# A change to a kernel

A Trainium2 kernel in Tile. Each change is traced through the code before it is run; then its result is given, and at the end why.

## The inputs

From the reference program:

~~~python
D_MODEL = 2048
BATCH = 1
SEQ = 512
DEPTH = 1
GMLP_WIDTH = 1024
GMLP_GROUPS = 8
GMLP_GROUP_DIM = GMLP_WIDTH // GMLP_GROUPS
CHUNK = 128
ATTN_HEADS = 8
HEAD_DIM = 128
ATTN_WIDTH = ATTN_HEADS * HEAD_DIM
Q_LORA_RANK = 512
IDX_HEADS = 16
IDX_HEAD_DIM = 64
IDX_ROPE_DIM = 32
INDEX_TOPK = 256
QUERY_BLOCK = 128
ROPE_THETA = 10000.0
FFN_HIDDEN = -(-8 * D_MODEL // (3 * 256)) * 256
N_MOD = 6
NORM_EPS = 1e-6
COL_UV = 0
COL_QLAT = COL_UV + 2 * GMLP_WIDTH
COL_K = COL_QLAT + Q_LORA_RANK
COL_V = COL_K + ATTN_WIDTH
COL_KIDX = COL_V + ATTN_WIDTH
COL_IDXW = COL_KIDX + IDX_HEAD_DIM
COL_GATE = COL_IDXW + IDX_HEADS
IN_COLS = COL_GATE + 2 * D_MODEL
kernel_name = "hybrid_gmlp_dsa_gated_block"
_drawn_inputs = setup_inputs
def setup_inputs(seed: int = 0) -> dict:
    key = jax.random.key(seed)
    ks = iter(jax.random.split(key, 32))
    f32 = jnp.float32
    def nrm(shape, scale):
        return jax.random.normal(next(ks), shape, f32) * scale
    def gain(shape):
        return 1.0 + 0.1 * jax.random.normal(next(ks), shape, f32)
    L = DEPTH
    return {
        "x": nrm((BATCH, SEQ, D_MODEL), 1.0),
        "c": nrm((BATCH, D_MODEL), 1.0),
        "w_mod": nrm((L, D_MODEL, N_MOD * D_MODEL), 0.5 * D_MODEL ** -0.5),
        "b_mod": nrm((L, N_MOD * D_MODEL), 0.01),
        "g_pre_mix": gain((L, D_MODEL)),
        "g_post_mix": gain((L, D_MODEL)),
        "w_in": nrm((L, D_MODEL, IN_COLS), D_MODEL ** -0.5),
        "gmlp_ln_g": gain((L, GMLP_WIDTH)),
        "gmlp_ln_b": nrm((L, GMLP_WIDTH), 0.02),
        "gmlp_w_s": nrm((L, GMLP_GROUPS, CHUNK, CHUNK), CHUNK ** -0.5),
        "gmlp_b_s": gain((L, GMLP_GROUPS, CHUNK)),
        "q_lat_norm_g": gain((L, Q_LORA_RANK)),
        "w_q_up": nrm((L, Q_LORA_RANK, ATTN_WIDTH), Q_LORA_RANK ** -0.5),
        "w_qidx_up": nrm((L, Q_LORA_RANK, IDX_HEADS * IDX_HEAD_DIM), Q_LORA_RANK ** -0.5),
        "kidx_ln_g": gain((L, IDX_HEAD_DIM)),
        "kidx_ln_b": nrm((L, IDX_HEAD_DIM), 0.02),
        "w_proj_a": nrm((L, GMLP_WIDTH, D_MODEL), GMLP_WIDTH ** -0.5),
        "w_proj_b": nrm((L, ATTN_WIDTH, D_MODEL), ATTN_WIDTH ** -0.5),
        "w_out": nrm((L, D_MODEL, D_MODEL), D_MODEL ** -0.5),
        "g_pre_ffn": gain((L, D_MODEL)),
        "g_post_ffn": gain((L, D_MODEL)),
        "w_ffn_gate": nrm((L, D_MODEL, FFN_HIDDEN), D_MODEL ** -0.5),
        "w_ffn_up": nrm((L, D_MODEL, FFN_HIDDEN), D_MODEL ** -0.5),
        "w_ffn_down": nrm((L, FFN_HIDDEN, D_MODEL), FFN_HIDDEN ** -0.5),
    }
def setup_inputs(seed=0):
    import zlib
    import numpy as np
    out = dict(_drawn_inputs(seed))
    spreads = {}
    factors = {'b_mod': 3.15,
     'gmlp_ln_b': 21.95,
     'q_lat_norm_g': 2.831,
     'kidx_ln_g': 3.442,
     'kidx_ln_b': 8.0,
     'gmlp_ln_g': 2.705}
    for name, (base, spread) in spreads.items():
        noise = np.random.default_rng([zlib.crc32(name.encode()), seed]).standard_normal(out[name].shape)
        drawn = base * np.exp(spread * noise) if base else spread * noise
        out[name] = __import__('jax').numpy.asarray(drawn.astype(out[name].dtype))
    for name, factor in factors.items():
        out[name] = (out[name] * factor).astype(out[name].dtype)
    return out
~~~

## The kernel

This version passes the check below. Parts that the changes do not touch are left out, as marked.

~~~python
from contextlib import ExitStack
import numpy as np
import concourse.bass as bass
import concourse.tile as tile
from concourse import mybir
from concourse.masks import make_identity
F32 = mybir.dt.float32
F32R = mybir.dt.float32r
I32 = mybir.dt.int32
AF = mybir.ActivationFunctionType
ALU = mybir.AluOpType
AX = mybir.AxisListType
P = 128
S = 512
D = 2048
KD = D // P
FF = 5632
KF = FF // P
H = 8
HI = 16
HT = 256
EPS = 1e-6
FILL = -3.3e38
MARK = -3.4028e38
NEG = -1e30
DMA_AHEAD = 4
SPLIT_AHEAD = 2
FILL_UNITS = 4
KA = 6
PREP_RATE = 0.6
MODS_M = 12
EV_SLACK = 0.0
PE_SLACK = 0.3
V_GPM, V_GOM, V_GPF, V_GOF, V_QG, V_LG, V_LB, N_VEC = 0, 16, 32, 48, 64, 68, 76, 84
class Side:
    def __init__(self, name, gen):
        self.name, self.gen, self.hold, self.ready, self.done = name, gen, 0, 0.0, False
        self.kind, self.arg = "ev", 0.0
        self.advance()
    def advance(self):
        try:
            self.kind, self.arg = next(self.gen)
        except StopIteration:
            self.done = True
class Step:
    def __init__(self, src, mm, n=1024, dur=5.2, post=None, pre=None, cost=0.0):
        self.src, self.mm, self.n, self.dur, self.post, self.pre, self.cost = src, mm, n, dur, post, pre, cost
def build(tc, a, out):
    nc = tc.nc
    with ExitStack() as ctx:
        ctx.enter_context(tc.manual_schedule())
        body(ctx, tc, nc, a, out)
def body(ctx, tc, nc, a, out):
    PSUM = bass.MemoryType.PSUM
    sy, gq = nc.sync, nc.gpsimd
    def tt(o, x, y, op):
        nc.vector.tensor_tensor(out=o, in0=x, in1=y, op=op)
    def ts(o, x, s1, op0, s2=None, op1=None):
        kw = {} if op1 is None else {"op1": op1}
        nc.vector.tensor_scalar(out=o, in0=x, scalar1=s1, scalar2=s2, op0=op0, **kw)
    def stt(o, x, s, y, op0, op1, **kw):
        nc.vector.scalar_tensor_tensor(out=o, in0=x, scalar=s, in1=y, op0=op0, op1=op1, **kw)
    def act(o, x, f, **kw):
        nc.scalar.activation(o, x, f, **kw)
    def f32(t):
        return t.bitcast(F32)
    def split(src, h, l):
        nc.scalar.copy(h, src)
        tt(l, src, f32(h), ALU.subtract)
    def pool(name, side="left", **kw):
        return tc.alloc_tile_pool(name=name, bufs=1, side=side, **kw)
    const = ctx.enter_context(tc.tile_pool(name="const", bufs=1))
    wp = ctx.enter_context(tc.tile_pool(name="wp", bufs=1))
    pp = ctx.enter_context(tc.tile_pool(name="pp", bufs=1, space=PSUM))
    drp = ctx.enter_context(tc.tile_pool(name="drp", bufs=1, space=bass.MemoryType.DRAM))
    def ps_mm(name="ps"):
        return pp.tile([P, 512], F32, name=name, tag="mm", bufs=4)
    def ps_aux(name="pa"):
        return pp.tile([P, 512], F32, name=name, tag="aux", bufs=4)
    def banks(name):
        return [ps_mm(name) if i < 4 else ps_aux(name) for i in range(8)]
    plan = []
    side = []
    loaded, parts = {}, {}
    now = {"pe": 0.0, "ve": 0.0}
    def start(name, gen):
        side.append(Side(name, gen))
        side[-1].ready = max(now["ve"], now["pe"]) + 1.0
        side.sort(key=lambda s: s.name in ("mods", "index"))
    def drain(*names):
        for s in list(side):
            while s.name in names and not s.done:
                if s.kind == "ev":
                    now["ve"] += s.arg
                if s.kind == "pe":
                    s.hold = s.arg[1] if isinstance(s.arg, tuple) else s.arg
                if s.kind == "wait":
                    for o in side:
                        if o is not s and not o.done:
                            now["ve"] += o.arg if o.kind == "ev" else 0.0
                            o.hold = o.arg[1] if isinstance(o.arg, tuple) else o.hold
                            o.advance()
                s.advance()
        side[:] = [s for s in side if not s.done]
    def load(i):
        if i < len(plan) and i not in loaded:
            st = plan[i]
            raw = wp.tile([P, 1024], F32, name="wraw", tag="wraw", bufs=3)
            sy.dma_start(raw[:, :st.n], st.src)
            loaded[i] = raw
    def divide(i):
        if i < len(plan) and i not in parts:
            st, raw = plan[i], loaded[i]
            h = wp.tile([P, 1024], F32R, name="wh", tag="wh", bufs=3)
            l = wp.tile([P, 1024], F32R, name="wl", tag="wl", bufs=3)
            split(raw[:, :st.n], h[:, :st.n], l[:, :st.n])
            parts[i] = (h, l)
# ... lines 118 to 155 left out
    def mm3(ps, wh, wl, xh, xl, first, last):
        nc.tensor.matmul(ps, wl, xh, start=first, stop=False)
        nc.tensor.matmul(ps, wh, xh, start=False, stop=False)
        nc.tensor.matmul(ps, wh, xl, start=False, stop=last)
    def nat3(ps, xh, xl, wh, wl, first, last):
        nc.tensor.matmul(ps, xl, wh, start=first, stop=False)
        nc.tensor.matmul(ps, xh, wh, start=False, stop=False)
        nc.tensor.matmul(ps, xh, wl, start=False, stop=last)
    ident = const.tile([P, P], F32, name="ident")
    make_identity(nc, ident)
    ones = const.tile([P, P], F32, name="ones")
    nc.vector.memset(ones, 1.0)
    eps = const.tile([P, 1], F32, name="eps")
    nc.vector.memset(eps, EPS)
    vec = const.tile([P, N_VEC], F32, name="vec")
    bmod = const.tile([P, 96], F32, name="bmod")
    macc = const.tile([P, 2, 96], F32, name="macc")
    mod = const.tile([P, 96], F32, name="mod")
    gsm = const.tile([P, KD], F32, name="gsm")
    gsf = const.tile([P, KD], F32, name="gsf")
    gg = const.tile([P, 32], F32, name="gg")
    q_d = drp.tile([H, P, S], F32, name="q_d")
    k_d = drp.tile([H, P, S], F32, name="k_d")
    kn_d = drp.tile([8, P, 512], F32, name="kn_d")
    v_d = drp.tile([H, P, 4, P], F32, name="v_d")
    qi_d = drp.tile([3, 4, P, 512], F32R, name="qi_d")
    x1_d = drp.tile([4, P, D], F32, name="x1_d")
    gg_d = drp.tile([32, P], F32, name="gg_d")
    xpool = pool("xpool")
    Xh = xpool.tile([P, 2, KD, HT], F32R, name="Xh")
    Xl = xpool.tile([P, 2, KD, HT], F32R, name="Xl")
    def two(t):
        return t.rearrange("p (a t) -> p a t", a=2)
    def xm(t, k):
        return t[:, :, k, :]
    def xs(t, k, tok):
        return t[:, tok // 2, k, (tok % 2) * P:(tok % 2) * P + P]
    def rstd_cols(acc, nt):
        pc = ps_aux("pc")
        for t in range(nt):
            nc.tensor.matmul(pc[:, t:t + 1], acc[:, t * P:(t + 1) * P], ones[:, 0:1], start=True, stop=True)
        return pc
    def rstd_of(pc, nt, n, pl):
        r = pl.tile([P, 4], F32, name="rs", tag="rs", bufs=1)
        act(r[:, :nt], pc[:, :nt], AF.Sqrt, bias=eps[:, 0:1], scale=1.0 / n)
        nc.vector.reciprocal(out=r[:, :nt], in_=r[:, :nt])
        return r
    def row_of(r, nt):
        pb = ps_aux("pb")
        for t in range(nt):
            nc.tensor.matmul(pb[:, t * P:(t + 1) * P], r[:, t:t + 1].to_broadcast([P, P]), ident, start=True, stop=True)
        return pb
    def rstd_row(acc, nt, n, pl):
        return row_of(rstd_of(rstd_cols(acc, nt), nt, n, pl), nt)
    class Mods:
        def __init__(self, name, side_, queue, bufs):
            self.pool, self.queue, self.bufs = pool(name, side_), queue, bufs
            self.cb = self.pool.tile([P, D], F32, name="cb")
            self.raw = {}
        def load(self, i):
            self.raw[i] = []
            for hf in range(2):
                w = self.pool.tile([P, 1024], F32, name="modw", tag="modw", bufs=self.bufs)
                self.queue.dma_start(w, a["w_mod"][i, :, hf * 1024:(hf + 1) * 1024])
                self.raw[i].append(w)
        def half(self, i, hf):
            w = self.raw[i][hf]
            stt(w, w, 1.0, self.cb[:, hf * 1024:(hf + 1) * 1024], ALU.mult, ALU.mult, accum_out=macc[:, hf, i:i + 1])
        def end(self, i):
            stt(mod[:, i:i + 1], macc[:, 0, i:i + 1], macc[:, 1, i:i + 1], bmod[:, i:i + 1], ALU.add, ALU.add)
        def gen(self, rows, cost=2.0):
            rows = list(rows)
            if rows:
                self.load(rows[0])
            for n, i in enumerate(rows):
                for hf in range(2):
                    yield "ev", cost
                    self.half(i, hf)
                self.end(i)
                if n + 1 < len(rows):
                    self.load(rows[n + 1])
    gp = pool("gp", "right")
    vg = gp.tile([P, 4, 1024], F32, name="vg")
    u = gp.tile([P, 8, S], F32, name="u")
    mods = Mods("mp", "left", sy, 4)
    stp = pool("stp")
    xt = [stp.tile([P, 4, S], F32, name=f"xt{g}") for g in range(4)]
# ... lines 243 to 250 left out
    def xk(k):
        return xt[k // 4][:, k % 4, :]
    xac = stp.tile([P, S], F32, name="xac")
    for k in range(KD):
        if k == 0:
            act(xac, xk(0), AF.Square)
        else:
            sq = stp.tile([P, S], F32, name="sq", tag="sq", bufs=2)
# ... lines 259 to 261 left out
    rx = stp.tile([P, S], F32, name="rx")
    nc.scalar.copy(rx, pb)
    def prep_a(k):
        mods.half(16 + k, 0)
        mods.half(16 + k, 1)
        mods.end(16 + k)
        mods.load(k)
        tt(xk(k), xk(k), rx, ALU.mult)
    def prep_b(k):
        mods.half(k, 0)
        mods.half(k, 1)
        mods.end(k)
        if k + 1 < KD:
            mods.load(17 + k)
        stt(gsm[:, k:k + 1], mod[:, 16 + k:17 + k], 1.0, vec[:, V_GPM + k:V_GPM + k + 1], ALU.add, ALU.mult)
        act(xk(k), xk(k), AF.Identity, bias=mod[:, k:k + 1], scale=gsm[:, k:k + 1])
        nc.scalar.copy(xm(Xh, k), two(xk(k)))
    def prep(k):
        if k == 0:
            prep_a(0)
        prep_b(k)
        if k + 1 < KD:
            prep_a(k + 1)
        tt(xm(Xl, k), two(xk(k)), f32(xm(Xh, k)), ALU.subtract)
    cur = {}
    def natural8(w, key, ks, first, last, post=None, pre=None):
        for k in ks:
            def mm(h, l, k=k):
                if k == first:
                    cur[key] = banks(key)
                for c in range(2):
                    for t in range(4):
                        nat3(cur[key][c * 4 + t], xs(Xh, k, t), xs(Xl, k, t), h[:, c * 512:(c + 1) * 512],
                             l[:, c * 512:(c + 1) * 512], k == first, k == last)
            plan.append(Step(a[w][k], mm, post=post if k == last else None,
                             pre=(lambda k=k: pre(k)) if pre else None))
    def feats8(w, key, ks, first, last, post=None, pre=None):
        for k in ks:
            def mm(h, l, k=k):
                if k == first:
                    cur[key] = banks(key)
                for m in range(8):
                    mm3(two(cur[key][m]), h[:, m * P:(m + 1) * P], l[:, m * P:(m + 1) * P], xm(Xh, k), xm(Xl, k),
                        k == first, k == last)
            plan.append(Step(a[w][k], mm, post=post if k == last else None,
                             pre=(lambda k=k: pre(k)) if pre else None))
    def natural4(src, key, nk, lhs, toks, done, pre=None):
        for kk in range(nk // 2):
            def mm(h, l, kk=kk):
                if kk == 0:
                    cur[key] = {t: ps_mm(key) for t in toks}
                for j in range(2):
                    k = 2 * kk + j
                    for t in toks:
                        xh, xl = lhs(k, t)
                        nat3(cur[key][t], xh, xl, h[:, j * 512:(j + 1) * 512], l[:, j * 512:(j + 1) * 512],
                             k == 0, k == nk - 1)
            end = kk == nk // 2 - 1
            plan.append(Step(src(kk), mm, dur=1.3 * len(toks), pre=pre if kk == 0 else None,
                             post=(lambda: done(cur[key])) if end else None))
    def ftile(src, ng, xh, xl, bank, done, m=P, n=S, pre=None):
        key = {}
        for g in range(ng):
            def mm(h, l, g=g):
                if g == 0:
                    key["ps"] = bank()
                o = two(key["ps"][:m]) if n == S else key["ps"][:m, :n]
                for j in range(8):
                    k = g * 8 + j
                    mm3(o, h[:, j * m:(j + 1) * m], l[:, j * m:(j + 1) * m], xh(k), xl(k), k == 0, k == ng * 8 - 1)
            plan.append(Step(src(g), mm, n=8 * m, dur=5.2 * n / S, pre=pre if g == 0 else None,
                             post=(lambda: done(key["ps"])) if g == ng - 1 else None))
    def hx(k):
        return xm(Xh, k)
    def lx(k):
        return xm(Xl, k)
    def xlhs(k, t):
        return xs(Xh, k, t), xs(Xl, k, t)
    prepared = {"n": 0, "f": 0.0}
    def prep_by(n):
        while prepared["n"] < min(n, KD):
            prep(prepared["n"])
            prepared["n"] += 1
            if prepared["n"] == KD:
                start("mods", mods.gen(range(32, 32 + MODS_M)))
    def prep_rate(k, n):
        prepared["f"] += n
        while prepared["f"] >= 1.0:
            prepared["f"] -= 1.0
            prep_by(prepared["n"] + 1)
        prep_by(k + 2)
    def gv_half():
        for i in range(8):
            nc.scalar.copy(vg[:, i % 4, (i // 4) * 512:(i // 4) * 512 + 512], cur["gps"][i])
    def u_half():
        for i in range(8):
            nc.scalar.copy(u[:, i, :], cur["ups"][i])
    gw = {}
    def rope(pl, dst, src, heads, half, c, s):
        x1, x2 = src[:, :, 0:half], src[:, :, half:2 * half]
        tm = [pl.tile([P, 256], F32, name=f"rt{i}", tag=f"rt{i}", bufs=1) for i in range(4)]
        t1, t2, t3, t4 = [t[:, :heads * half].rearrange("p (h d) -> p h d", d=half) for t in tm]
        tt(t1, x2, s, ALU.mult)
        tt(t3, x1, c, ALU.mult)
        tt(t2, x1, s, ALU.mult)
        tt(t4, x2, c, ALU.mult)
        tt(dst[:, :, 0:half], t3, t1, ALU.subtract)
        tt(dst[:, :, half:2 * half], t4, t2, ALU.add)
    def tables(pl, *names):
        t = {}
        for n in names:
            t[n] = pl.tile([P, 4, 64 if n[3] == "q" else 16], F32, name=n)
            gq.dma_start(t[n], a[n])
        return t
    def rope_q(pl, tab, dst, src, t):
        rope(pl, dst.rearrange("p (h d) -> p h d", d=P), src.rearrange("p (h d) -> p h d", d=P), 4, 64,
             tab["cosq"][:, t:t + 1, :].to_broadcast([P, 4, 64]), tab["sinq"][:, t:t + 1, :].to_broadcast([P, 4, 64]))
    kx = {}
    def k_out():
        stp.release()
        p = kx["p"] = pool("kxp")
        tab = tables(p, "cosq", "sinq")
        e = []
        for i in range(8):
            e.append(p.tile([P, 512], F32, name=f"kx{i}"))
# ... lines 387 to 390 left out
        def chain():
            for i in range(8):
                yield "ev", 2.2
                rope_q(p, tab, e[i], e[i], i % 4)
                gq.dma_start(kn_d[i], e[i])
        start("krope", chain())
        g = gw["p"] = pool("gw", "right")
        gw["bs"] = g.tile([P, 8, P], F32, name="bs")
        gw["ws"] = g.tile([P, 8, P], F32, name="ws")
        gw["trw"] = g.tile([P, P], F32, name="trw")
        gq.dma_start(gw["bs"], a["gmlp_b_s"].partition_broadcast(P))
        gq.dma_start(gw["ws"], a["gmlp_w_s"])
        gq.dma_start(gw["trw"], a["trw"])
    natural8("w_gv", "gps", range(KA), 0, KA - 1, gv_half, lambda k: prep_by(k + 2))
    feats8("w_u", "ups", range(KA), 0, KA - 1, u_half, lambda k: prep_rate(0, PREP_RATE))
    natural8("w_k", "kps", range(KD), 0, KD - 1, k_out, lambda k: prep_rate(k, PREP_RATE))
    def gv_end():
# ... lines 408 to 411 left out
        def ln():
            yield "ev", 2.0
            mk = g.tile([P, P], I32, name="mk")
            zero = g.tile([P, P], F32, name="zero")
# ... lines 416 to 419 left out
            mv = g.tile([P, 4, 2], F32, name="gmv")
            for t in range(4):
                act(vg[:, t, :], vg[:, t, :], AF.Gelu_apprx_tanh)
                yield "ev", 1.4
                st = g.tile([P, 2, 6], F32, name="gst", tag="gst", bufs=2)
# ... lines 425 to 427 left out
            sd = g.tile([P, 4], F32, name="gsd")
            rs = g.tile([P, 4], F32, name="grs")
# ... lines 430 to 437 left out
    def u_end():
        drain("ln", "mods", "krope")
        kx["p"].release()
        mods.pool.release()
        ya["p"] = pool("ya_p")
        ya["h"] = ya["p"].tile([P, 8, S], F32R, name="ya_h")
        ya["l"] = ya["p"].tile([P, 8, S], F32R, name="ya_l")
# ... lines 445 to 447 left out
        def sv():
            act(u[:, 0, :], u[:, 0, :], AF.Gelu_apprx_tanh)
            for w in range(8):
                yield "pe", 2
                sv = ps_aux("sv")
                for c in range(4):
                    nc.tensor.matmul(sv[:, c * P:(c + 1) * P], vg[:, c, w * P:(w + 1) * P], ws[:, w, :],
                                     start=True, stop=True)
                rw = ps_aux("rw")
# ... lines 457 to 460 left out
                t0 = g.tile([P, P], F32, name="t0", tag="t0", bufs=1)
                stt(t0, rw[:, :P], vec[:, V_LB + w:V_LB + w + 1], bs[:, w, :], ALU.mult, ALU.add)
                t1 = g.tile([P, 4, P], F32, name="t1", tag="t1", bufs=1)
                stt(t1, sv.rearrange("p (c t) -> p c t", t=P), vec[:, V_LG + w:V_LG + w + 1],
                    t0[:, None, :].to_broadcast([P, 4, P]), ALU.mult, ALU.add)
                t1 = t1.rearrange("p c t -> p (c t)")
                tt(t1, t1, u[:, w, :], ALU.mult)
                split(t1, ya["h"][:, w, :], ya["l"][:, w, :])
        start("sv", sv())
    natural8("w_gv", "gps2", range(KA, KD), KA, KD - 1, gv_end)
    feats8("w_u", "ups2", range(KA, KD), KA, KD - 1, u_end)
    ql = {}
    def ql_start():
        ql["g0"] = pool("gap0")
        ql["mg"] = [ql["g0"].tile([P, S], F32, name=f"mg{j}") for j in range(3)]
        p = ql["p"] = pool("qlp")
        ql["h"] = p.tile([P, 4, S], F32R, name="qlh")
        ql["l"] = p.tile([P, 4, S], F32R, name="qll")
        tp = ql["tp"] = pool("qtp", "right")
        ql["ac"] = tp.tile([P, S], F32, name="qac")
        ql["raw"] = ql["mg"][:3] + [tp.tile([P, S], F32, name="qraw")]
    def ql_done(m):
        def done(ps):
            raw = ql["raw"][m]
            nc.scalar.copy(raw, ps)
            if m == 0:
                act(ql["ac"], raw, AF.Square)
            else:
                sq = ql["tp"].tile([P, S], F32, name="qsq", tag="qsq", bufs=1)
                act(sq, raw, AF.Square)
                tt(ql["ac"], ql["ac"], sq, ALU.add)
            if m == 3:
                start("qln", qln())
        return done
    def qln():
        p = ql["tp"]
        yield "pe", 1
        pc = rstd_cols(ql["ac"], 4)
        yield "ev", 0.3
        r = rstd_of(pc, 4, 512, p)
        yield "pe", 1
        pb = row_of(r, 4)
        for m in range(4):
            yield "ev", 1.3
            raw = ql["raw"][m]
            stt(raw, raw, vec[:, V_QG + m:V_QG + m + 1], pb, ALU.mult, ALU.mult)
            nc.scalar.copy(ql["h"][:, m, :], raw)
            tt(ql["l"][:, m, :], raw, f32(ql["h"][:, m, :]), ALU.subtract)
    for m in range(4):
        ftile(lambda g, m=m: a["w_ql"][m, g], 2, hx, lx, ps_mm, ql_done(m), pre=ql_start if m == 0 else None)
    M = {}
    def m_start():
        drain("sv", "qln")
        ql["tp"].release()
        gw["p"].release()
        gp.release()
        b = M["bp"] = pool("bias_p", "right")
        M["bias"] = [b.tile([P, P * (i + 1)], F32, name=f"bias{i}") for i in range(4)]
        kk = M["kkp"] = pool("kkp", "right")
        M["tri"] = kk.tile([P, P], F32, name="tri")
        M["idxw"] = kk.tile([P, 4, HI], F32, name="idxw")
        M["kk_h"] = kk.tile([P, S], F32R, name="kk_h")
        M["kk_l"] = kk.tile([P, S], F32R, name="kk_l")
        p = M["p"] = pool("kvp")
        M.update(tables(p, "cosq", "sinq", "cosi", "sini"))
        gq.dma_start(M["tri"], a["tri"])
        for n in ("kidx_ln_g", "kidx_ln_b"):
            M[n] = p.tile([P, 64], F32, name=n)
            gq.dma_start(M[n], a[n].partition_broadcast(P))
    def to_heads(dst_d, c, t, ps):
        o = M["p"].tile([P, 512], F32, name="kT", tag="kT", bufs=2)
        nc.scalar.copy(o, ps)
        gq.dma_start(dst_d[c * 4:(c + 1) * 4, :, t * P:(t + 1) * P].rearrange("h p t -> p h t"),
                     o.rearrange("p (h t) -> p h t", t=P))
    def ki_done(ps):
        m_start()
        p = M["p"]
        kiT = p.tile([P, 512], F32, name="kiT", tag="krope", bufs=3)[:80]
        nc.scalar.copy(kiT, ps[:80])
        def chain():
            yield "pe", 1
            kin = ps_aux("kin")
            for t in range(4):
                nc.tensor.transpose(kin[:, t * P:t * P + 80], kiT[:, t * P:(t + 1) * P], ident[:80, :80])
            yield "ev", 3.5
            kv = kin.rearrange("p (t d) -> p t d", d=P)
            ts(M["idxw"], kv[:, :, 64:80], float(HI ** -0.5 * 64 ** -0.5), ALU.mult)
            mv = p.tile([P, 4, 2], F32, name="kmv")
            for t in range(4):
                st = p.tile([P, 6], F32, name="kst", tag="kst", bufs=2)
                nc.vector.bn_stats(out=st, in_=kv[:, t, 0:64])
                nc.vector.bn_aggr(out=mv[:, t, :], in_=st)
            sd = p.tile([P, 4], F32, name="ksd")
            rs = p.tile([P, 4], F32, name="krs")
            act(sd, mv[:, :, 1], AF.Sqrt, bias=eps[:, 0:1], scale=1.0)
            kn = p.tile([P, 512], F32, name="kn", tag="krope", bufs=3)[:, :256].rearrange("p (t d) -> p t d", d=64)
            for t in range(4):
                ts(kn[:, t, :], kv[:, t, 0:64], mv[:, t, 0:1], ALU.subtract)
            nc.vector.reciprocal(out=rs, in_=sd)
            for t in range(4):
                stt(kn[:, t, :], kn[:, t, :], rs[:, t:t + 1], M["kidx_ln_g"], ALU.mult, ALU.mult)
            tt(kn, kn, M["kidx_ln_b"][:, None, :].to_broadcast([P, 4, 64]), ALU.add)
            yield "ev", 4.0
            rope(p, kn, kn, 4, 16, M["cosi"], M["sini"])
            h = p.tile([P, 512], F32R, name="knh", tag="kT", bufs=2)[:, :256].rearrange("p (t d) -> p t d", d=64)
            nc.scalar.copy(h, kn)
            two_ = [p.tile([P, 512], F32, name=f"ks{i}", tag="kev", bufs=4).rearrange("p (t a d) -> p t a d", a=2, d=64)
                    for i in range(2)]
            for i in range(2):
                nc.scalar.copy(two_[0][:, :, i, :], f32(h))
            tt(two_[1][:, :, 0, :], kn, f32(h), ALU.subtract)
            nc.vector.tensor_copy(two_[1][:, :, 1, :], two_[1][:, :, 0, :])
            yield "pe", 2
            pt = [ps_aux("kt") for _ in range(2)]
            for i in range(2):
                for t in range(4):
                    nc.tensor.transpose(pt[i][:, t * P:(t + 1) * P], two_[i][:, t].rearrange("p a d -> p (a d)"), ident)
            yield "ev", 0.5
            nc.scalar.copy(M["kk_h"], pt[0])
            nc.scalar.copy(M["kk_l"], pt[1])
        def kt_chain():
            x = {}
            def fetch(i):
                if i < 8:
                    x[i] = p.tile([P, 512], F32, name="kn", tag="kn", bufs=2)
                    gq.dma_start(x[i], kn_d[i])
            fetch(0)
            for i in range(8):
                fetch(i + 1)
                yield "next", 0.0
                yield "pe", 1
                pt = ps_aux("kt")
                for hh in range(4):
                    nc.tensor.transpose(pt[:, hh * P:(hh + 1) * P], x[i][:, hh * P:(hh + 1) * P], ident)
                yield "ev", 0.1
                to_heads(k_d, i // 4, i % 4, pt)
        start("ki", chain())
        start("kt", kt_chain())
    ftile(lambda g: a["w_ki"][g], 2, hx, lx, ps_aux, ki_done, m=80)
    def evac(ps):
        out_ = {}
        for n, t in enumerate(ps):
            out_[t] = M["p"].tile([P, 512], F32, name="kev", tag="kev", bufs=4)
            nc.scalar.copy(out_[t], ps[t])
        return out_
    def rope_heads(dst_d, c, last=False):
        def done(ps):
            drain("rope")
            e = evac(ps)
            p = M["p"]
            def chain():
                for t0 in range(0, 4, 2):
                    rs = []
                    for t in range(t0, t0 + 2):
                        yield "ev", 2.2
                        x = p.tile([P, 512], F32, name="krope", tag="krope", bufs=3)
                        rope_q(p, M, x, e[t], t)
                        rs.append(x)
                    yield "pe", 2
                    pt = [ps_aux("pt") for _ in rs]
                    for x, q in zip(rs, pt):
                        for hh in range(4):
                            nc.tensor.transpose(q[:, hh * P:(hh + 1) * P], x[:, hh * P:(hh + 1) * P], ident)
                    yield "ev", 0.1
                    for t, q in zip(range(t0, t0 + 2), pt):
                        to_heads(dst_d, c, t, q)
            start("rope", chain())
            if last:
                start("after", g_start())
        return done
    def v_done(c):
        def done(ps):
            for t, e in evac(ps).items():
                gq.dma_start(v_d[c * 4:(c + 1) * 4, :, t, :].rearrange("h p d -> p h d"),
                             e.rearrange("p (h d) -> p h d", d=P))
        return done
    def qi_done(c):
        def done(ps):
            drain("rope")
            e = evac(ps)
            p = M["p"]
            def chain():
                for t in ps:
                    yield "ev", 2.2
                    ev = e[t].rearrange("p (h d) -> p h d", d=64)
                    rope(p, ev, ev, 8, 16, M["cosi"][:, t:t + 1, :].to_broadcast([P, 8, 16]),
                         M["sini"][:, t:t + 1, :].to_broadcast([P, 8, 16]))
                    qs = []
                    for g in range(2):
                        q = p.tile([P, 512], F32R, name="qs", tag="krope", bufs=3)
                        qs.append(q)
                        q = q.rearrange("p (h a d) -> p h a d", a=2, d=64)
                        nc.scalar.copy(q[:, :, 0, :], ev[:, g * 4:g * 4 + 4])
                        tt(q[:, :, 1, :], ev[:, g * 4:g * 4 + 4], f32(q[:, :, 0, :]), ALU.subtract)
                    yield "pe", 2
                    pt = [ps_aux("pt") for _ in range(2)]
                    for g in range(2):
                        for w in range(4):
                            nc.tensor.transpose(pt[g][:, w * P:(w + 1) * P],
                                                f32(qs[g][:, w * P:(w + 1) * P]), ident)
                    yield "ev", 0.1
                    for g in range(2):
                        o = p.tile([P, 512], F32R, name="qiT", tag="kT", bufs=2)
                        nc.scalar.copy(o, pt[g])
                        gq.dma_start(qi_d[t - 1, c * 2 + g], o)
                M[f"qi{c}"] = True
            start("rope", chain())
            if c == 0:
                start("index", index())
        return done
    def qlhs(k, t):
        return ql["h"][:, k, t * P:(t + 1) * P], ql["l"][:, k, t * P:(t + 1) * P]
    def index():
        def me():
            return [s for s in side if s.name == "index"][0]
        bias, tri = M["bias"], M["tri"]
        ix = M["ixp"] = pool("ixp", "right")
        nc.vector.tensor_copy(bias[0], tri)
        low = ix.tile([P, P], F32, name="low")
        ts(low, tri, FILL / NEG, ALU.mult)
        m8 = ix.tile([P, 4, 8], F32, name="m8")
        todo = [(i, c * 2 + g) for c in range(2) for i in (3, 2, 1) for g in range(2)]
        gran = {}
        def fetch(n):
            if n < len(todo) and n not in gran and f"qi{todo[n][1] // 2}" in M:
                i, g = todo[n]
                gran[n] = ix.tile([P, 512], F32R, name="qT", tag="qT", bufs=2)
                gq.dma_start(gran[n], qi_d[i - 1, g])
        for c in range(2):
            while f"qi{c}" not in M:
                yield "wait", 0.0
            for n, i in enumerate((3, 2, 1)):
                w, acc = P * (i + 1), bias[i]
                h = 0
                while h < 8:
                    for f in range(2):
                        fetch(c * 6 + n * 2 + h // 4 + f)
                    yield "pe", (1, min(4, 8 - h))
                    pl = []
# ... lines 700 to 707 left out
                    for q in pl:
                        rl = ix.tile([P, S], F32, name="rl", tag="rl", bufs=3)
                        act(rl[:, :w], q[:, :w], AF.Relu)
                        sc = M["idxw"][:, i, c * 8 + h:c * 8 + h + 1]
                        if c == 0 and h == 0:
                            ts(acc, rl[:, :w], sc, ALU.mult)
                        else:
# ... lines 715 to 726 left out
        M["indexed"] = True
    def chunk(w, c, nk, lhs, toks, done, pre=None):
        natural4(lambda kk: a[w][c, kk], f"{w}{c}", nk, lhs, toks, done, pre)
    G = {}
    def g_start():
        yield "ev", 0.0
        while any(s.name in ("rope", "kt") and not s.done for s in side):
            yield "wait", 0.0
        M["p"].release()
        ql["p"].release()
        G["gap"] = pool("gap")
        ql["mg"] += [G["gap"].tile([P, S], F32, name=f"mg{j}") for j in range(3, 13)]
        G["ybp"] = pool("ybp")
        G["yb"] = G["ybp"].tile([P, 8, S], F32, name="yb")
        while "indexed" not in M:
            yield "wait", 0.0
        M["ixp"].release()
        M["kkp"].release()
        yield from attention()
        G["atp"].release()
        M["bp"].release()
        g2 = G["g2"] = pool("mgp2", "right")
        ql["mg"] += [g2.tile([P, S], F32, name=f"mg{j}") for j in range(13, KD)]
        G["mods"] = Mods("mp2", "right", gq, 4)
        gq.dma_start(G["mods"].cb, a["c"].partition_broadcast(P))
        start("mods", G["mods"].gen(range(32 + MODS_M, 96)))
    def attention():
        at = G["atp"] = pool("atp", "right")
        bias = M["bias"]
        units = [(h, pr) for h in range(H) for pr in ((0, 3), (1, 2))]
        hd, soft, trans, yps = {}, {}, {}, {}
        def fetch(h):
            if h < H:
                t = [at.tile([P, S], F32, name=n, tag=n, bufs=2) for n in ("qh", "kh", "vh")]
                gq.dma_start(t[0], q_d[h])
                gq.dma_start(t[1], k_d[h])
                gq.dma_start(t[2].rearrange("p (t d) -> p t d", d=P), v_d[h])
                hd[h] = t
        def parts_(pr):
            return [(pr[0], 0), (pr[1], P * (pr[0] + 1))]
        def values(n):
            h, pr = units[n]
            if pr[0] == 0:
                yps[h] = ps_mm("yp")
            pT, vh = trans.pop(n), hd[h][2]
            for i, o in parts_(pr):
                for w in range(i + 1):
                    nc.tensor.matmul(yps[h][:, i * P:(i + 1) * P], vh[:, w * P:(w + 1) * P],
                                     pT[:, o + w * P:o + (w + 1) * P], start=(w == 0), stop=(w == i))
        fetch(0)
        yield "ev", 0.0
        pts, pss = {}, {}
        for s in range(len(units) + 2):
            if s % 2 == 0 and s < len(units):
                fetch(s // 2 + 1)
            yield "pe", 4
            if s >= 2:
# ... lines 784 to 797 left out
            yield "ev", 2.6
            if s >= 2 and s % 2 == 1:
                h = units[s - 2][0]
                nc.scalar.copy(G["yb"][:, h, :], yps.pop(h))
            if s < len(units):
                pr = units[s][1]
                sc = soft[s] = at.tile([P, 640], F32, name="sc", tag="sc", bufs=2)
                mx = at.tile([P, 2], F32, name="mx", tag="mx", bufs=2)
                sm = at.tile([P, 2], F32, name="sm", tag="sm", bufs=2)
# ... lines 807 to 815 left out
            if 1 <= s <= len(units):
                n = s - 1
                pT = trans[n] = at.tile([P, 640], F32, name="pT", tag="pT", bufs=2)
# ... lines 819 to 825 left out
    def gate(w, j, dst, pre=None):
        ftile(lambda g: a[w][j, g], 2, hx, lx, ps_mm, lambda ps: act(dst(), ps, AF.Tanh, scale=0.5), pre=pre)
    def project(w, j, dst, pre=None):
        def done(ps):
            stt(dst(), dst(), 1.0, ps, ALU.add, ALU.mult)
            if w == "w_proj_b":
                tt(ql["mg"][j], ql["mg"][j], dst(), ALU.add)
                merged(j)
        ftile(lambda g: a[w][j], 1, lambda k: two(ya["h"][:, k, :]), lambda k: two(ya["l"][:, k, :]), ps_mm, done,
              pre=pre)
    def gated_a(j):
        gate("w_ga", j, lambda j=j: ql["mg"][j])
        project("w_proj_a", j, lambda j=j: ql["mg"][j])
    gated_a(0)
    chunk("w_qi", 0, 4, qlhs, range(1, 4), qi_done(0))
# ... lines 841 to 849 left out
    def gb_of(j):
        def tile_():
            if j not in gb:
                gb[j] = G["gbp"].tile([P, S], F32, name="gb", tag="gb", bufs=4)
            return gb[j]
        return tile_
    def b_start():
        drain("after")
        for h in range(H):
            split(G["yb"][:, h, :], ya["h"][:, h, :], ya["l"][:, h, :])
        G["ybp"].release()
        G["gbp"] = pool("gbp")
    def merged(j):
        if j == KD - 4:
            start("merge", merge_all())
        elif j > KD - 4:
            split(two(ql["mg"][j]), xm(Xh, j), xm(Xl, j))
    def merge_all():
        for j in range(KD - 3):
            yield "ev", 0.7
            split(two(ql["mg"][j]), xm(Xh, j), xm(Xl, j))
    first = True
    for j in list(range(KD - 3, KD)) + list(range(KD - 3)):
# ... lines 873 to 878 left out
    O = {}
    def o_start():
        drain("merge", "mods")
        G["mods"].pool.release()
        G["g2"].release()
        G["gbp"].release()
        G["gap"].release()
        ql["g0"].release()
        ya["p"].release()
        O["p"] = p = pool("op")
# ... lines 889 to 892 left out
        O["row"] = p.tile([P, D], F32, name="ggrow")
        def rows():
            yield "pe", 1
            pg = ps_aux("pg")
            nc.tensor.transpose(pg[:32, :P], gg, ident)
            yield "ev", 0.1
            e = p.tile([32, P], F32, name="gge")
            nc.scalar.copy(e, pg[:32, :P])
            gq.dma_start(gg_d, e)
            gq.dma_start(O["row"], gg_d[0:16].rearrange("a b -> (a b)").partition_broadcast(P))
        start("rows", rows())
    def mix_start(hf):
        p = O["p"]
        O["mix", hf] = p.tile([P, 2, D], F32, name="mix", tag="mix", bufs=2)
        O["ssq", hf] = p.tile([P, 2, 4], F32, name="ssq", tag="ssq", bufs=2)
        O["x", hf] = p.tile([P, 2, D], F32, name="xn", tag="xn", bufs=1)
        for t in range(2):
            gq.dma_start(O["x", hf][:, t, :], a["x"][hf * 2 + t])
    def mix_done(hf, g):
        mix, ssq = O["mix", hf], O["ssq", hf]
        for t in range(2):
            for c in range(2):
                ps, o = O["ps"][t, c], g * 1024 + c * 512
                junk = O["p"].tile([P, 512], F32, name="junk", tag="junk", bufs=2)
                act(junk, ps, AF.Square, scale=0.5, accum_out=ssq[:, t, g * 2 + c:g * 2 + c + 1])
                tt(mix[:, t, o:o + 512], ps, O["row"][:, o:o + 512], ALU.mult)
        if g == 1:
            start("mix", mix_chain(hf))
    def root(ssq, p):
        r = p.tile([P, 1], F32, name="rc", tag="rc", bufs=4)
        nc.vector.reduce_sum(out=r, in_=ssq, axis=AX.X)
        act(r, r, AF.Sqrt, bias=eps[:, 0:1], scale=1.0 / D)
        return r
    def mix_chain(hf):
# ... lines 927 to 931 left out
        ss2 = p.tile([P, 2, 2], F32, name="ss2", tag="ss2", bufs=2)
        r2 = {}
        def norm(t):
            nc.vector.reciprocal(out=r2[t], in_=r2[t])
            for c in range(2):
                act(xn[:, t, c * 1024:(c + 1) * 1024], mix[:, t, c * 1024:(c + 1) * 1024], AF.Copy,
                    scale=r2[t][:, 0:1])
        for t in range(2):
            for c in range(2):
# ... lines 941 to 943 left out
                junk = p.tile([P, 1024], F32, name="junk2", tag="junk2", bufs=1)
                act(junk, m, AF.Square, accum_out=ss2[:, t, c:c + 1])
                if t == 1 and c == 0:
                    norm(0)
            gq.dma_start(x1_d[hf * 2 + t], mix[:, t, :])
            yield "next", 0.2
            r2[t] = root(ss2[:, t, :], p)
        yield "next", 0.2
        norm(1)
        yield "next", 0.0
        for kk in range(0, KD, 4):
            yield "pe", 2
# ... lines 956 to 960 left out
            for j in range(4):
                yield "ev", 0.4
                k = kk + j
                h2 = p.tile([P, HT], F32, name="h2", tag="h2", bufs=2)
# ... lines 965 to 968 left out
    for hf in range(2):
        for g in range(2):
            for k in range(KD):
                def mm(h, l, hf=hf, g=g, k=k):
                    if k == 0:
                        O["ps"] = {(t, c): ps_mm("po") for t in range(2) for c in range(2)}
                    for t in range(2):
                        for c in range(2):
                            nat3(O["ps"][t, c], xs(Xh, k, hf * 2 + t), xs(Xl, k, hf * 2 + t),
                                 h[:, c * 512:(c + 1) * 512], l[:, c * 512:(c + 1) * 512], k == 0, k == KD - 1)
                def pre(hf=hf, g=g, k=k):
                    if hf == 0 and g == 0 and k == 0:
                        o_start()
                    if g == 0 and k == 8:
                        mix_start(hf)
                plan.append(Step(a["w_out"][g, k], mm, dur=2.6, pre=pre,
                                 post=(lambda hf=hf, g=g: mix_done(hf, g)) if k == KD - 1 else None))
    hid = {}
    def hid_of(j):
        if j not in hid:
            hid[j] = O["fp"][-1].tile([P, S], F32, name=f"hid{j}")
        return hid[j]
    def unit(j, hf, pre=None):
        n, o = (S, 0) if hf is None else (HT, hf * HT)
        sg = {}
        def gate_done(ps):
            sg[0] = O["fp"][0].tile([P, S], F32, name="sg", tag="sg", bufs=2)
            act(sg[0][:, :n], ps[:, :n], AF.Silu)
        def up_done(ps):
            tt(hid_of(j)[:, o:o + n], sg[0][:, :n], ps[:, :n], ALU.mult)
        xh = hx if hf is None else lambda k: Xh[:, hf, k, :]
        xl = lx if hf is None else lambda k: Xl[:, hf, k, :]
        ftile(lambda g: a["w_ffn_gate"][j, g], 2, xh, xl, ps_mm, gate_done, n=n, pre=pre)
        ftile(lambda g: a["w_ffn_up"][j, g], 2, xh, xl, ps_mm, up_done, n=n)
    def f_start():
        drain("mix")
        O["p"].release()
        O["fp"].append(pool("fp1", "right"))
# ... lines 1007 to 1012 left out
    E = {}
    def d_start():
        xpool.release()
        p = E["p"] = pool("dp")
        E["row"] = p.tile([P, D], F32, name="frow")
        gq.dma_start(E["row"], gg_d[16:32].rearrange("a b -> (a b)").partition_broadcast(P))
        E["f"] = p.tile([P, 4, 1024], F32, name="fo")
        E["x1"] = p.tile([P, 4, D], F32, name="x1")
        E["ssq"] = p.tile([P, 4, 4], F32, name="fssq")
    def d_split(k):
        hh = E["p"].tile([P, S], F32R, name="hh", tag="hh", bufs=3)
        hl = E["p"].tile([P, S], F32R, name="hl", tag="hl", bufs=3)
        split(hid[k], hh, hl)
        E[k] = hh, hl
    def f_of(t, g, c):
        return E["f"][:, t, c * 512:(c + 1) * 512] if g == 0 else hid[t * 2 + c]
    def d_evac(t, g):
        for c in range(2):
            ps = E["ps"][t, c]
            o = g * 1024 + c * 512
            junk = E["p"].tile([P, 512], F32, name="junk", tag="junk", bufs=2)
            act(junk, ps, AF.Square, accum_out=E["ssq"][:, t, g * 2 + c:g * 2 + c + 1])
            tt(f_of(t, g, c), ps, E["row"][:, o:o + 512], ALU.mult)
    def d_mm(t, k, h, l):
        hh, hl = E[k]
        for c in range(2):
            nat3(E["ps"][t, c], hh[:, t * P:(t + 1) * P], hl[:, t * P:(t + 1) * P], h[:, c * 512:(c + 1) * 512],
                 l[:, c * 512:(c + 1) * 512], k == 0, k == KF - 1)
    def d_end(t):
        d_evac(t, 1)
        r = root(E["ssq"][:, t, :], E["p"])
        nc.vector.reciprocal(out=r, in_=r)
        f, o = E["f"][:, t, :], out[t]
        stt(f, f, r, E["x1"][:, t, :1024], ALU.mult, ALU.add)
        sy.dma_start(o[:, :1024], f)
        for c in range(2):
            f, n = f_of(t, 1, c), 1024 + c * 512
            stt(f, f, r, E["x1"][:, t, n:n + 512], ALU.mult, ALU.add)
            sy.dma_start(o[:, n:n + 512], f)
    for g in range(2):
        for k in range(KF):
            def mm(h, l, g=g, k=k):
                if k == 0:
                    b = banks("dn")
                    E["ps"] = {(t, c): b[t * 2 + c] for t in range(4) for c in range(2)}
                if g == 1 and k == KF - 2:
                    E["w"] = h, l
                    return
                for t in range(4):
                    if g == 1 and k == KF - 1:
                        d_mm(t, k - 1, *E["w"])
                    d_mm(t, k, h, l)
                    if g == 1 and k == KF - 1:
                        d_end(t)
            def pre(g=g, k=k):
                if g == 0 and k == 0:
                    d_start()
                    d_split(0)
                    d_split(1)
                if k + 2 < KF:
                    d_split(k + 2)
                elif g == 0:
                    d_split(k + 2 - KF)
                if g == 1 and k == 4:
                    for t in range(4):
                        gq.dma_start(E["x1"][:, t, :], x1_d[t])
            def post(g=g):
                for t in range(4):
                    d_evac(t, 0)
# ... lines 1082 to 1087 left out
def _rope(seq, dim):
    inv = (np.float32(1.0) / (np.float32(10000.0) ** (np.arange(0, dim, 2, dtype=np.float32) / np.float32(dim))))
    ang = np.arange(seq, dtype=np.float32)[:, None] * inv.astype(np.float32)[None, :]
    return np.cos(ang), np.sin(ang)
def _tiles(w, g=8, m=P):
    K, M = w.shape
    return w.reshape(K // (P * g), g, P, M // m, m).transpose(3, 0, 2, 1, 4).reshape(M // m, K // (P * g), P, g * m)
def _col(v, n):
    return np.asarray(v).reshape(n, P).T
# ... lines 1097 to 1136 left out
def program(shapes):
    import concourse.bacc as bacc
    nc = bacc.Bacc("TRN2", target_bir_lowering=False, num_devices=1)
    aps = {n: nc.dram_tensor(f"in_{n}_dram", s, F32, kind="ExternalInput").ap() for n, s in shapes.items()}
    out = nc.dram_tensor("out_0_dram", (4, P, D), F32, kind="ExternalOutput").ap()
    with tile.TileContext(nc) as tc:
        build(tc, aps, out)
    return nc
def kernel(**inputs):
    from concourse.bass_utils import run_bass_kernel_spmd
    arrays = layout(inputs)
    nc = program({n: v.shape for n, v in arrays.items()})
    r = run_bass_kernel_spmd(nc, [{f"in_{n}_dram": v for n, v in arrays.items()}], core_ids=[0])
    got = np.asarray(r.results[0]["out_0_dram"])
    return np.ascontiguousarray(got.reshape(1, S, D))
~~~

## The check

Each version is built for the chip and then run in the instruction-level simulator with its race detector on. The run must end, and the outputs must be finite and agree with the reference within bounds. A version can fail by a data race, a semaphore race, a deadlock, NaN or inf, wrong values, a read of memory that it has not written, or a refusal by the build. The simulator fills memory that was never written with NaN and refuses most reads of bytes that still belong to an earlier tile. Tile gives a tile its slot at its first write; tiles of one tag take their slots in the order in which the code first writes them, while other ready work may be reordered; a deadlock over slots is found when the kernel is built.

## Change 1, to the kernel above

~~~diff
--- before.py
+++ after.py
@@ -510,7 +510,6 @@
         ftile(lambda g, m=m: a["w_ql"][m, g], 2, hx, lx, ps_mm, ql_done(m), pre=ql_start if m == 0 else None)
     M = {}
     def m_start():
-        drain("sv", "qln")
         ql["tp"].release()
         gw["p"].release()
         gp.release()
@@ -522,26 +521,30 @@
         M["kk_h"] = kk.tile([P, S], F32R, name="kk_h")
         M["kk_l"] = kk.tile([P, S], F32R, name="kk_l")
         p = M["p"] = pool("kvp")
-        M.update(tables(p, "cosq", "sinq", "cosi", "sini"))
-        gq.dma_start(M["tri"], a["tri"])
         for n in ("kidx_ln_g", "kidx_ln_b"):
             M[n] = p.tile([P, 64], F32, name=n)
             gq.dma_start(M[n], a[n].partition_broadcast(P))
+        M.update(tables(p, "cosi", "sini", "cosq", "sinq"))
+        gq.dma_start(M["tri"], a["tri"])
     def to_heads(dst_d, c, t, ps):
         o = M["p"].tile([P, 512], F32, name="kT", tag="kT", bufs=2)
         nc.scalar.copy(o, ps)
         gq.dma_start(dst_d[c * 4:(c + 1) * 4, :, t * P:(t + 1) * P].rearrange("h p t -> p h t"),
                      o.rearrange("p (h t) -> p h t", t=P))
     def ki_done(ps):
-        m_start()
-        p = M["p"]
-        kiT = p.tile([P, 512], F32, name="kiT", tag="krope", bufs=3)[:80]
+        kiT = ql["tp"].tile([P, S], F32, name="kiT", tag="qsq", bufs=1)[:80]
         nc.scalar.copy(kiT, ps[:80])
         def chain():
+            while any(s.name in ("sv", "qln") and not s.done for s in side):
+                yield "wait", 0.0
             yield "pe", 1
             kin = ps_aux("kin")
             for t in range(4):
                 nc.tensor.transpose(kin[:, t * P:t * P + 80], kiT[:, t * P:(t + 1) * P], ident[:80, :80])
+            m_start()
+            p = M["p"]
+            start("kt", kt_chain())
+            yield "next", 0.0
             yield "ev", 3.5
             kv = kin.rearrange("p (t d) -> p t d", d=P)
             ts(M["idxw"], kv[:, :, 64:80], float(HI ** -0.5 * 64 ** -0.5), ALU.mult)
@@ -579,7 +582,7 @@
             nc.scalar.copy(M["kk_h"], pt[0])
             nc.scalar.copy(M["kk_l"], pt[1])
         def kt_chain():
-            x = {}
+            x, p = {}, M["p"]
             def fetch(i):
                 if i < 8:
                     x[i] = p.tile([P, 512], F32, name="kn", tag="kn", bufs=2)
@@ -595,9 +598,10 @@
                 yield "ev", 0.1
                 to_heads(k_d, i // 4, i % 4, pt)
         start("ki", chain())
-        start("kt", kt_chain())
     ftile(lambda g: a["w_ki"][g], 2, hx, lx, ps_aux, ki_done, m=80)
     def evac(ps):
+        if "p" not in M:
+            drain("ki")
         out_ = {}
         for n, t in enumerate(ps):
             out_[t] = M["p"].tile([P, 512], F32, name="kev", tag="kev", bufs=4)
@@ -689,6 +693,9 @@
         for c in range(2):
             while f"qi{c}" not in M:
                 yield "wait", 0.0
+            for f in range(2):
+                fetch(c * 6 + f)
+                yield "next", 0.0
             for n, i in enumerate((3, 2, 1)):
                 w, acc = P * (i + 1), bias[i]
                 h = 0
@@ -735,7 +742,7 @@
         M["p"].release()
         ql["p"].release()
         G["gap"] = pool("gap")
-        ql["mg"] += [G["gap"].tile([P, S], F32, name=f"mg{j}") for j in range(3, 13)]
+        ql["mg"] += [G["gap"].tile([P, S], F32, name=f"mg{j}") for j in range(3, 14)]
         G["ybp"] = pool("ybp")
         G["yb"] = G["ybp"].tile([P, 8, S], F32, name="yb")
         while "indexed" not in M:
@@ -746,7 +753,7 @@
         G["atp"].release()
         M["bp"].release()
         g2 = G["g2"] = pool("mgp2", "right")
-        ql["mg"] += [g2.tile([P, S], F32, name=f"mg{j}") for j in range(13, KD)]
+        ql["mg"] += [g2.tile([P, S], F32, name=f"mg{j}") for j in range(14, KD)]
         G["mods"] = Mods("mp2", "right", gq, 4)
         gq.dma_start(G["mods"].cb, a["c"].partition_broadcast(P))
         start("mods", G["mods"].gen(range(32 + MODS_M, 96)))
~~~

### Trace

1. The hunks in order.
- `m_start` loses `drain("sv", "qln")`, and its DMA issue order changes.
- `ki_done` no longer calls `m_start`. `kiT` moves from kvp (tag `krope`) to `ql["tp"]`, tag `qsq`, bufs=1. The chain yields "wait" while sv or qln is unfinished, writes `kin`, then calls `m_start` and starts "kt".
- `kt_chain` binds `p` itself.
- `evac` gains `drain("ki")` if "p" is not in `M`.
- `index` prefetches two `qT` tiles (bufs=2) per `c`.
- `gap` holds mg3..mg13 (11 tiles) and `mgp2` holds mg14, mg15.

2. Which waits went with the drain? sv writes `ya["h"]`, `ya["l"]` from `u`, `vg`, `bs`, `ws`. qln reads `ql["raw"]`, whose first three entries are mg0..mg2, and writes `ql["h"]`, `ql["l"]`. The releases of qtp, gw and gp must follow both generators. The chain has `while any(s.name in ("sv", "qln") and not s.done for s in side): yield "wait", 0.0` before the call, so no release is traced under a live user. That question closes for the pools, but not for mg0 and `ya`.

3. Could `gated_a(0)` get ahead of qln? Its gate writes mg0 through `act(dst(), ps, AF.Tanh, scale=0.5)`, and `stt(raw, raw, ...)` at m=0 must be traced first. qln starts at the post of the fourth `w_ql` ftile. Then come two `w_ki` steps and two `w_ga` steps, nominally 5.2 each, about 20.8 before the Tanh. The read of raw[0] is qln's third item of work plus one: pe 1, ev 0.3, pe 1, ev 1.3. All of qln asks for two PE units and 0.3 + 4 x 1.3 = 5.5 of evacuation time. The margin is large by the printed costs, but the loop that advances sides (`run`) is partly left out, so this is a schedule margin and no dependency enforces it.

4. Could `project` read `ya` before sv writes it? sv starts in `u_end`. The eight `w_ql` steps, two `w_ki` and two `w_ga` steps precede the projection: twelve steps. sv has eight rounds of "pe", 2. Even one round per step finishes at step eight. qln and sv together need 18 PE units over twelve steps. The same scheduler caveat remains; nothing printed leads to a failure.

5. `ql["h"]` is next read by `chunk("w_qi", 0, 4, qlhs, ...)`, after the projection as well, so it is later than the gate.

6. `kiT`: the `qsq` slot was last read by `tt(ql["ac"], ql["ac"], sq, ALU.add)` for m=3, traced before `w_ki` finishes. `sq` is [P,S] F32 and `kiT` is [P,S] sliced to 80 partitions, equal size. The ScalarE copy from PSUM writes all 80 x 512 elements. The transposes read `kiT[:, t*P:(t+1)*P]` against `ident[:80, :80]` and are traced before `ql["tp"].release()`. The written bytes cover every read.

7. Pool nesting. The right stack at `m_start` is gp, gw, qtp; releases run qtp, gw, gp, in order. The left top is qlp after gap0, and `kvp` goes above it. The printed plan steps between (`w_ga`, `w_proj_a`) allocate no pool. `g_start` later releases kvp, then qlp. The nesting holds.

8. Who touches `M` before it is filled? `chain` sets `p = M["p"]` after `m_start`, and "kt" starts after that, so `x, p = {}, M["p"]` is valid inside `Side`'s first `advance`. `kt_chain` is defined before `start("ki", chain())`. The first printed user after is `qi_done(0)` through `evac`, where `if "p" not in M: drain("ki")` finishes it. Inside that drain a "wait" advances all other sides, so sv and qln progress and the loop ends. `start` sorts `side`, while drain's outer loop walks `list(side)`.

9. Is `kk_h` written before `index` reads it? The case is "p" in `M` with ki still midway. Between `w_ki` and `qi_done(0)` lie gate 10.4, project 5.2 and two `w_qi` steps of 3.9, about 23. ki costs pe 1, ev 3.5, ev 4.0, pe 2, ev 0.5. `index` then also waits for `qi0`, set after three rope rounds (ev 2.2 and pe 2 each), and `start` sorts "index" behind other sides. The order is comfortable by the printed costs.

10. `kev` slots: `evac` for `w_qi` takes three of four, and ki's `two_` takes two, 5 > 4. If ki's `two_` were traced after that evac but before the rope reads, a slot cycle would be possible. By step 9 ki reaches `two_` roughly ten units after it resumes, against about 23. Forced draining inside `evac` happens before the `kev` allocation. No cycle follows on the expected order.

11. PSUM: `kin` holds one of four aux banks until the `kn` work ends. "kt" holds one at a time, and its transpose for a reused bank waits on VectorE and ScalarE reads that need earlier TensorE work and, in `to_heads`, a `kT` slot. No loop arises.

12. The index prefetch. For c=0, fetch(0), fetch(1); the old first trip at h=0 fetched exactly these, and `n not in gran` makes the repeat a no-op. At h=4 fetch(2) reuses slot 0 after group 0's heads h=0..3. Middle trip n=1: granules 2, 3. For c=1, fetch(6) and fetch(7) follow the end of the c=0 loop, where granules 4 and 5 have been consumed. `f"qi{...}" in M` holds after the while loop. `me()` is defined on a listed side; the new yields come after the qi wait. The granule-reading lines are left out.

13. Space during attention, in bytes. Left: Xh+Xl 65536, ya 32768, gap0 6144, gap 22528, yb 16384; wp 36864; const about 3200. Sum 183424. Right: bias 5120; atp 12288 + 5120 + 5120 + 128 = 22656. Total 211200. The Trainium skill's SBUF page gives about 208 KiB usable, leaving about 1,600. Lines of `attention` are left out; printed tiles fit. In the index phase: 183424 + 5120 + 4864 + 10880 = 204288, with about 8,500 left for unseen tiles. After attention and `b_start`: 183424 - 16384 + 8192 + g2 4096 + mods 24576 = 203904, which fits.

14. mg indices: 3..13 appended, then 14, 15; the list keeps length 16 and order. mg13 is now available earlier.

15. The reordered DMAs write separate tiles; `cosi` and `sini` are filled before `rope(p, kn, ...)`, since Tile tracks each tile.

16. Weighing: no certain fault was found. The most exposed new access is the gate's Tanh into mg0 against qln's read of raw[0], closed only by the four intervening steps and qln's costs. After it come the roughly 1,600 spare bytes in attention and the order of `kk_h`. The forecast is a pass, with moderate doubt from the left-out scheduling lines.

Verdict before the run: it passes the check (chance of passing: 75 in 100).

### Result

The version deadlocked.

~~~text
DeadlockException: Deadlock detected!
Tile wraw_3069 (needed by I-3070, InstDMACopy from kernel.py::109) is waiting for a slot of tag 'wraw' (without tag= or offset=, a tile's tag is its name) of pool 'wp' (bufs=3); all of that tag's slots are held by wraw_2889, wraw_2944, wraw_2999.
Tile kev_2990 (needed by I-2991, InstTensorCopy from kernel.py::608) is waiting for a slot of tag 'kev' (without tag= or offset=, a tile's tag is its name) of pool 'kvp' (bufs=4); all of that tag's slots are held by kev_2986, kev_2988, ks0_2962, ks1_2963.
Tile w_v0_3029 (needed by I-3039, InstMatmult from kernel.py::161) is waiting for a slot of tag 'mm' of pool 'pp' (bufs=4); all of that tag's slots are held by w_qi0_2925, w_v0_3026, w_v0_3027, w_v0_3028.
If the tiles on a line above must be live at the same time, raise bufs= for their tag or give some of them another tag.
  line 1155, in kernel: nc = program({n: v.shape for n, v in arrays.items()})
  line 1149, in program: with tile.TileContext(nc) as tc:
~~~

## Trying a fix

Step 10 found it: ks0_2962, ks1_2963, kev_2986 and kev_2988 fill kev; kev_2990 waits. A repair must trace ki's transposes before evac. Its drain now runs only without "p", so it becomes unconditional. Steps 3 and 4 rest on similar margins; a drain before gated_a(0) closes them.

~~~diff
--- before.py
+++ after.py
@@ -601,6 +601,5 @@
     ftile(lambda g: a["w_ki"][g], 2, hx, lx, ps_aux, ki_done, m=80)
     def evac(ps):
-        if "p" not in M:
-            drain("ki")
+        drain("ki")
         out_ = {}
         for n, t in enumerate(ps):
@@ -841,8 +840,8 @@
         ftile(lambda g: a[w][j], 1, lambda k: two(ya["h"][:, k, :]), lambda k: two(ya["l"][:, k, :]), ps_mm, done,
               pre=pre)
-    def gated_a(j):
-        gate("w_ga", j, lambda j=j: ql["mg"][j])
+    def gated_a(j, pre=None):
+        gate("w_ga", j, lambda j=j: ql["mg"][j], pre=pre)
         project("w_proj_a", j, lambda j=j: ql["mg"][j])
-    gated_a(0)
+    gated_a(0, lambda: drain("sv", "qln"))
     chunk("w_qi", 0, 4, qlhs, range(1, 4), qi_done(0))
     chunk("w_v", 0, KD, xlhs, range(4), v_done(0))
~~~

With ki finished before every evac, both ks tiles have all their readers traced ahead of the kev copies, so the four slots can turn over and the mm and wraw waits clear. The early drain keeps the mg0 and ya order. The new risk is slot orders in left-out lines that the deadlock hid. It weighs less than the closed cycle. Chance of passing: 80 in 100.

The patched version passed the check.

The run confirms that the build now completes and the check passes, not on a chip. The unconditional `drain("ki")` cures the fault. The drain before `gated_a(0)` is order that no run showed to be needed; it gives up any interleaving of "sv" and "qln" with the `w_ga` matmuls on TensorE. It also lets "ki" resume earlier, and the run does not separate the effects of the two drains. That it precedes the Tanh into mg0 rests on left-out lines that call `pre`. The slot rule alone does not bear out "A repair must trace": `bufs=5` for `kev` would hold the 2 + 3 tiles. No run tried it, and by the printed tiles its 2048 more bytes would not fit while `kvp` and `ixp` are both allocated.

## Why change 1 failed

The rule is that a slot's new tile waits for the last readers of the old one, so those readers must not themselves wait, through in-order issue or through data, for work that needs the new tile. It comes from the check's slot rule and from the in-order issue that this kernel's `tc.manual_schedule()` sets. In the messages, `kev_2990` waits while two `ks` tiles hold slots, and a matmul of the next chunk, `w_v0`, waits for a bank while `w_qi0_2925` still holds one. Likely that matmul stood ahead of the chain's transposes on TensorE, which closes the cycle; the lines that advance the chain are left out. Before the change, "ki" started directly in `ki_done`, after a forced drain, and did not wait through later steps for "sv" and "qln".

On a chip. The build stops while the instructions are being ordered, so no program exists and nothing reaches a chip.

The trace in hindsight. Step 10 found the exact overlap, "5 > 4", and then dismissed it. It set about ten units of "ki" work against about 23 units of plan, but counted the 23 from the end of `w_ki`. The chain resumes only when "sv" and "qln" end, and step 4 had counted 18 PE units for them. "Even one round per step" in step 4 was an assumption; no printed line grants that rate.

Step 10's "Forced draining inside `evac` happens before the `kev` allocation" fails once "p" is in `M`. Step 8's use of the guard holds for its own question, whether `M["p"]` exists, but does not carry over to `kev`: `yield "pe", 2` still separates `two_` from its transposes.

Step 9 rested `kk_h` on costs too; in the patched version `drain("ki")` precedes the start of "index" and closes it. Step 16 ranked the mg0 access as the most exposed and left the `kev` overlap out of its list. The failing run reported nothing about mg0, and the patched version adds a drain there, so neither run shows whether the margins of steps 3 and 4 would have held.

Step 13's index phase, with about 8,500 bytes left, leaves out the first part of that phase. "index" starts while `kvp` and qlp are still allocated. With the trace's figures, 183424 - 38912 (gap and yb) + 16384 (qlp) + 29696 (the larger tiles of `kvp`) + 20864 (right side) is 211456 bytes, which leaves about 1,400, less than the roughly 1,600 of attention.

To carry over. When a change delays a generator and replaces a forced drain by a conditional one, check whether the condition means "finished" or only "begun". For each yield between a tile's creation and its last reader, count the tag's slots against the next code that uses that tag, and do not let estimated costs stand in for a drain.
